# Reassigning the merge stage's gate and output products between the two weight/PSUM sets, with matching hand-over blocks in the neighbouring stages

A Trainium2 kernel in raw Bass, reviewed for correctness before it was run.

## The reference

~~~python
import jax, jax.numpy as jnp
from jax import lax
import numpy as np
D_MODEL = 1024
BATCH = 1
SEQ = 1024
DEPTH = 1
DEC_BATCH = 1
DEC_SEQ = 32
PAST_LEN = 512
CHUNK = 64
D_LRU = 1024
N_LRU_BLOCKS = 8
LRU_BLOCK = D_LRU // N_LRU_BLOCKS
CONV_WIDTH = 4
LRU_C = 8.0
N_RET_HEADS = 8
RET_QK_DIM = 128
RET_V_DIM = 128
D_RET_QK = N_RET_HEADS * RET_QK_DIM
D_RET_V = N_RET_HEADS * RET_V_DIM
ROPE_BASE = 10000.0
N_GROUPS = 4
EXPERTS_PER_GROUP = 8
N_EXPERTS = N_GROUPS * EXPERTS_PER_GROUP
TOP_K = 2
D_EXPERT = 512
MOE_BLOCK = 128
EPS = 1e-6
IN_WIDTHS = (D_LRU, D_LRU, D_RET_QK, D_RET_QK, D_RET_V, D_RET_V, D_MODEL, D_MODEL)
D_IN = sum(IN_WIDTHS)
kernel_name = "hybrid_rglru_retention_hmoe_stream_step"
def rms_norm(x, g):
    xf = x.astype(jnp.float32)
    y = xf * lax.rsqrt(jnp.mean(xf * xf, axis=-1, keepdims=True) + EPS)
    return (y * g.astype(jnp.float32)).astype(x.dtype)
def rope(x, pos):
    half = x.shape[-1] // 2
    inv = jnp.power(ROPE_BASE, -jnp.arange(half, dtype=jnp.float32) / half)
    ang = pos.astype(jnp.float32)[:, None] * inv[None, :]
    cos = jnp.cos(ang)[None, :, None, :]
    sin = jnp.sin(ang)[None, :, None, :]
    x1, x2 = x[..., :half], x[..., half:]
    return jnp.concatenate([x1 * cos - x2 * sin, x1 * sin + x2 * cos], axis=-1)
def lru_scan(a, b, h0):
    b = b.at[:, 0].add(a[:, 0] * h0)
    def comb(l, r):
        return (l[0] * r[0], r[0] * l[1] + r[1])
    _, h = lax.associative_scan(comb, (a, b), axis=1)
    return h
def retention(q, k, v, s0, chunk):
    B, L, H, DK = q.shape
    DV = v.shape[-1]
    nc = L // chunk
    log_g = jnp.log1p(-jnp.power(2.0, -5.0 - jnp.arange(H, dtype=jnp.float32)))
    idx = jnp.arange(chunk, dtype=jnp.float32)
    intra = jnp.exp(log_g[:, None, None] * jnp.abs(idx[:, None] - idx[None, :]))
    q_dec = jnp.exp(log_g[None, :] * (idx[:, None] + 1.0))
    k_dec = jnp.exp(log_g[None, :] * (chunk - 1.0 - idx[:, None]))
    chunk_dec = jnp.exp(log_g * chunk)
    qc = q.reshape(B, nc, chunk, H, DK)
    kc = k.reshape(B, nc, chunk, H, DK)
    vc = v.reshape(B, nc, chunk, H, DV)
    scores = jnp.einsum('bnihd,bnjhd->bnhij', qc, kc) * intra[None, None]
    o_intra = jnp.einsum('bnhij,bnjhe->bnihe', scores, vc)
    kv = jnp.einsum('bnjhd,bnjhe->bnhde', kc * k_dec[None, None, :, :, None], vc)
    def step(s, kv_n):
        return chunk_dec[None, :, None, None] * s + kv_n, s
    s_final, s_in = lax.scan(step, s0, jnp.moveaxis(kv, 1, 0))
    s_in = jnp.moveaxis(s_in, 0, 1)
    o_cross = jnp.einsum('bnihd,bnhde->bnihe', qc * q_dec[None, None, :, :, None], s_in)
    return (o_intra + o_cross).reshape(B, L, H, DV), s_final
def head_group_norm(o, g):
    mu = jnp.mean(o, axis=-1, keepdims=True)
    var = jnp.mean(jnp.square(o - mu), axis=-1, keepdims=True)
    return (o - mu) * lax.rsqrt(var + EPS) * g.astype(jnp.float32).reshape(N_RET_HEADS, RET_V_DIM)
def mixer(xn, pos, conv_state, lru_h0, ret_s0, chunk, w_in, conv_w, conv_b, lru_wa, lru_ba,
          lru_wx, lru_bx, lru_lambda, ret_gn_g, w_lru_o, w_ret_o, w_out):
    B, L, _ = xn.shape
    dt = xn.dtype
    f32 = jnp.float32
    split_idx = [int(s) for s in np.cumsum(IN_WIDTHS)[:-1]]
    proj = xn @ w_in
    lx, lg, q, k, v, rg, ga, gb = jnp.split(proj, split_idx, axis=-1)
    xp = jnp.concatenate([conv_state.astype(lx.dtype), lx], axis=1)
    xc = conv_b + sum(xp[:, j:j + L] * conv_w[j] for j in range(CONV_WIDTH))
    new_conv = xp[:, -(CONV_WIDTH - 1):]
    xb = xc.reshape(B, L, N_LRU_BLOCKS, LRU_BLOCK)
    r = jax.nn.sigmoid((jnp.einsum('blnc,ncd->blnd', xb, lru_wa).reshape(B, L, D_LRU) + lru_ba).astype(f32))
    i = jax.nn.sigmoid((jnp.einsum('blnc,ncd->blnd', xb, lru_wx).reshape(B, L, D_LRU) + lru_bx).astype(f32))
    log_a = -LRU_C * r * jax.nn.softplus(-lru_lambda.astype(f32))
    a = jnp.exp(log_a)
    mult = jnp.sqrt(-jnp.expm1(2.0 * log_a))
    mult = jnp.where((pos == 0)[None, :, None], 1.0, mult)
    hs = lru_scan(a, mult * i * xc.astype(f32), lru_h0.astype(f32))
    new_h = hs[:, -1]
    y_lru = (jax.nn.gelu(lg.astype(f32)) * hs).astype(dt) @ w_lru_o
    qh = rope(q.reshape(B, L, N_RET_HEADS, RET_QK_DIM).astype(f32), pos)
    kh = rope(k.reshape(B, L, N_RET_HEADS, RET_QK_DIM).astype(f32), pos) * (RET_QK_DIM ** -0.5)
    vh = v.reshape(B, L, N_RET_HEADS, RET_V_DIM).astype(f32)
    o, new_s = retention(qh, kh, vh, ret_s0.astype(f32), chunk)
    o = head_group_norm(o, ret_gn_g).reshape(B, L, D_RET_V)
    y_ret = (jax.nn.silu(rg.astype(f32)) * o).astype(dt) @ w_ret_o
    merged = jax.nn.sigmoid(ga.astype(f32)) * y_lru.astype(f32) + jax.nn.sigmoid(gb.astype(f32)) * y_ret.astype(f32)
    out = merged.astype(dt) @ w_out
    return out, new_conv, new_h, new_s
def hier_moe(x, w_rg, b_rg, w_re, b_re, w_gate, w_up, w_down):
    T = x.shape[0]
    dt = x.dtype
    f32 = jnp.float32
    g_logits = (x @ w_rg).astype(f32) + b_rg.astype(f32)
    g_prob = jax.nn.softmax(g_logits, axis=-1)
    _, grp = lax.top_k(g_logits, 1)
    g_top = jnp.take_along_axis(g_prob, grp, axis=1)[:, 0]
    e_logits = ((x @ w_re).astype(f32) + b_re.astype(f32)).reshape(T, N_GROUPS, EXPERTS_PER_GROUP)
    sel = jnp.take_along_axis(e_logits, grp[:, :, None], axis=1)[:, 0]
    e_prob = jax.nn.softmax(sel, axis=-1)
    topv, topi = lax.top_k(e_prob, TOP_K)
    topv = topv / jnp.sum(topv, axis=-1, keepdims=True)
    gate = g_top[:, None] * topv
    eid = grp * EXPERTS_PER_GROUP + topi
    A = T * TOP_K
    flat_e = eid.reshape(A)
    flat_tok = jnp.repeat(jnp.arange(T, dtype=jnp.int32), TOP_K)
    flat_w = gate.reshape(A)
    order = jnp.argsort(flat_e, stable=True)
    se = flat_e[order]
    counts = jnp.bincount(flat_e, length=N_EXPERTS)
    padded = (counts + MOE_BLOCK - 1) // MOE_BLOCK * MOE_BLOCK
    pad_end = jnp.cumsum(padded)
    pad_start = pad_end - padded
    start = jnp.cumsum(counts) - counts
    dest = pad_start[se] + jnp.arange(A, dtype=jnp.int32) - start[se]
    nb = (A + N_EXPERTS * (MOE_BLOCK - 1) + MOE_BLOCK - 1) // MOE_BLOCK
    P = nb * MOE_BLOCK
    row_tok = jnp.zeros((P,), jnp.int32).at[dest].set(flat_tok[order])
    row_w = jnp.zeros((P,), f32).at[dest].set(flat_w[order])
    block_e = jnp.minimum(jnp.searchsorted(pad_end, jnp.arange(nb) * MOE_BLOCK, side='right'), N_EXPERTS - 1)
    xbuf = x[row_tok].reshape(nb, MOE_BLOCK, x.shape[1])
    def block_fn(args):
        xb, e = args
        h = jax.nn.silu((xb @ w_gate[e]).astype(f32)) * (xb @ w_up[e]).astype(f32)
        return h.astype(dt) @ w_down[e]
    ybuf = lax.map(block_fn, (xbuf, block_e)).reshape(P, x.shape[1])
    out = jnp.zeros((T, x.shape[1]), f32).at[row_tok].add(ybuf.astype(f32) * row_w[:, None])
    return out.astype(dt)
def run_trunk(x, pos, conv_s, lru_s, ret_s, chunk, norm_mix_g, w_in, conv_w, conv_b, lru_wa, lru_ba,
              lru_wx, lru_bx, lru_lambda, ret_gn_g, w_lru_o, w_ret_o, w_out, norm_ffn_g,
              w_router_group, b_router_group, w_router_expert, b_router_expert,
              w_exp_gate, w_exp_up, w_exp_down, norm_final_g):
    B, L, D = x.shape
    convs, lrus, rets = [], [], []
    h = x
    for l in range(DEPTH):
        mix, c_new, h_new, s_new = mixer(
            rms_norm(h, norm_mix_g[l]), pos, conv_s[l], lru_s[l], ret_s[l], chunk,
            w_in[l], conv_w[l], conv_b[l], lru_wa[l], lru_ba[l], lru_wx[l], lru_bx[l],
            lru_lambda[l], ret_gn_g[l], w_lru_o[l], w_ret_o[l], w_out[l])
        h = h + mix
        ffn = hier_moe(rms_norm(h, norm_ffn_g[l]).reshape(B * L, D), w_router_group[l], b_router_group[l],
                       w_router_expert[l], b_router_expert[l], w_exp_gate[l], w_exp_up[l], w_exp_down[l])
        h = h + ffn.reshape(B, L, D)
        convs.append(c_new)
        lrus.append(h_new)
        rets.append(s_new)
    y = rms_norm(h, norm_final_g)
    return y, jnp.stack(convs), jnp.stack(lrus), jnp.stack(rets)
def setup_inputs(seed: int = 0) -> dict:
    key = jax.random.key(seed)
    ks = jax.random.split(key, 32)
    f32 = jnp.float32
    nrm = lambda k, shape, s: jax.random.normal(k, shape, f32) * s
    u = jax.random.uniform(ks[12], (DEPTH, D_LRU), f32, 0.9 ** (1.0 / LRU_C), 0.999 ** (1.0 / LRU_C))
    return {
        'x_prompt': nrm(ks[0], (BATCH, SEQ, D_MODEL), 1.0),
        'x_sample': nrm(ks[1], (DEC_BATCH, DEC_SEQ, D_MODEL), 1.0),
        'cache_conv': nrm(ks[2], (DEPTH, DEC_BATCH, CONV_WIDTH - 1, D_LRU), 1.0),
        'state_lru': nrm(ks[3], (DEPTH, DEC_BATCH, D_LRU), 0.5),
        'state_ret': nrm(ks[4], (DEPTH, DEC_BATCH, N_RET_HEADS, RET_QK_DIM, RET_V_DIM), 0.3),
        'norm_mix_g': 1.0 + nrm(ks[5], (DEPTH, D_MODEL), 0.02),
        'w_in': nrm(ks[6], (DEPTH, D_MODEL, D_IN), D_MODEL ** -0.5),
        'conv_w': nrm(ks[7], (DEPTH, CONV_WIDTH, D_LRU), CONV_WIDTH ** -0.5),
        'conv_b': nrm(ks[8], (DEPTH, D_LRU), 0.02),
        'lru_wa': nrm(ks[9], (DEPTH, N_LRU_BLOCKS, LRU_BLOCK, LRU_BLOCK), LRU_BLOCK ** -0.5),
        'lru_ba': nrm(ks[10], (DEPTH, D_LRU), 0.02),
        'lru_wx': nrm(ks[11], (DEPTH, N_LRU_BLOCKS, LRU_BLOCK, LRU_BLOCK), LRU_BLOCK ** -0.5),
        'lru_bx': nrm(ks[13], (DEPTH, D_LRU), 0.02),
        'lru_lambda': jnp.log(u) - jnp.log1p(-u),
        'ret_gn_g': 1.0 + nrm(ks[14], (DEPTH, D_RET_V), 0.02),
        'w_lru_o': nrm(ks[15], (DEPTH, D_LRU, D_MODEL), D_LRU ** -0.5),
        'w_ret_o': nrm(ks[16], (DEPTH, D_RET_V, D_MODEL), D_RET_V ** -0.5),
        'w_out': nrm(ks[17], (DEPTH, D_MODEL, D_MODEL), D_MODEL ** -0.5),
        'norm_ffn_g': 1.0 + nrm(ks[18], (DEPTH, D_MODEL), 0.02),
        'w_router_group': nrm(ks[19], (DEPTH, D_MODEL, N_GROUPS), D_MODEL ** -0.5),
        'b_router_group': nrm(ks[20], (DEPTH, N_GROUPS), 0.01),
        'w_router_expert': nrm(ks[21], (DEPTH, D_MODEL, N_EXPERTS), D_MODEL ** -0.5),
        'b_router_expert': nrm(ks[22], (DEPTH, N_EXPERTS), 0.01),
        'w_exp_gate': nrm(ks[23], (DEPTH, N_EXPERTS, D_MODEL, D_EXPERT), D_MODEL ** -0.5),
        'w_exp_up': nrm(ks[24], (DEPTH, N_EXPERTS, D_MODEL, D_EXPERT), D_MODEL ** -0.5),
        'w_exp_down': nrm(ks[25], (DEPTH, N_EXPERTS, D_EXPERT, D_MODEL), D_EXPERT ** -0.5),
        'norm_final_g': 1.0 + nrm(ks[26], (D_MODEL,), 0.02),
    }
def reference(x_prompt, x_sample, cache_conv, state_lru, state_ret, norm_mix_g, w_in, conv_w, conv_b,
              lru_wa, lru_ba, lru_wx, lru_bx, lru_lambda, ret_gn_g, w_lru_o, w_ret_o, w_out, norm_ffn_g,
              w_router_group, b_router_group, w_router_expert, b_router_expert,
              w_exp_gate, w_exp_up, w_exp_down, norm_final_g):
    B, L, _ = x_prompt.shape
    DB, DL, _ = x_sample.shape
    pos_p = jnp.arange(L, dtype=jnp.int32)
    conv0 = jnp.zeros((DEPTH, B, CONV_WIDTH - 1, D_LRU), x_prompt.dtype)
    lru0 = jnp.zeros((DEPTH, B, D_LRU), jnp.float32)
    ret0 = jnp.zeros((DEPTH, B, N_RET_HEADS, RET_QK_DIM, RET_V_DIM), jnp.float32)
    y_prompt, conv_prompt, lru_prompt, ret_prompt = run_trunk(
        x_prompt, pos_p, conv0, lru0, ret0, CHUNK, norm_mix_g, w_in, conv_w, conv_b, lru_wa, lru_ba,
        lru_wx, lru_bx, lru_lambda, ret_gn_g, w_lru_o, w_ret_o, w_out, norm_ffn_g,
        w_router_group, b_router_group, w_router_expert, b_router_expert,
        w_exp_gate, w_exp_up, w_exp_down, norm_final_g)
    pos_s = PAST_LEN + jnp.arange(DL, dtype=jnp.int32)
    y_sample, conv_sample, lru_sample, ret_sample = run_trunk(
        x_sample, pos_s, cache_conv, state_lru, state_ret, DL, norm_mix_g, w_in, conv_w, conv_b,
        lru_wa, lru_ba, lru_wx, lru_bx, lru_lambda, ret_gn_g, w_lru_o, w_ret_o, w_out, norm_ffn_g,
        w_router_group, b_router_group, w_router_expert, b_router_expert,
        w_exp_gate, w_exp_up, w_exp_down, norm_final_g)
    return (y_prompt, y_sample, conv_prompt, lru_prompt, ret_prompt, conv_sample, lru_sample, ret_sample)
_drawn_inputs = setup_inputs
def setup_inputs(seed=0):
    import zlib
    import numpy as np
    out = dict(_drawn_inputs(seed))
    spreads = {}
    factors = {'lru_ba': 8.0,
     'lru_bx': 7.033,
     'ret_gn_g': 3.101,
     'b_router_group': 5.128,
     'b_router_expert': 4.013,
     'norm_final_g': 2.79}
    for name, (base, spread) in spreads.items():
        noise = np.random.default_rng([zlib.crc32(name.encode()), seed]).standard_normal(out[name].shape)
        drawn = base * np.exp(spread * noise) if base else spread * noise
        out[name] = __import__('jax').numpy.asarray(drawn.astype(out[name].dtype))
    for name, factor in factors.items():
        out[name] = (out[name] * factor).astype(out[name].dtype)
    return out
~~~

## The kernel before

This version passed the check below.

Parts that the change does not touch are left out, as marked.

~~~python
from contextlib import ExitStack
import numpy as np
import concourse.bass as bass
from concourse import mybir
F32 = mybir.dt.float32
F32R = mybir.dt.float32r
U32 = mybir.dt.uint32
I32 = mybir.dt.int32
ALU = mybir.AluOpType
ACT = mybir.ActivationFunctionType
AX = mybir.AxisListType
ds = bass.ds
P = 128
D = 1024
KD = D // P
SEQ = 1024
DEC = 32
PAST = 512
T = SEQ + DEC
NT = SEQ // P
NTILE = NT + 1
CT = 3
CW = T // CT
CONV = 4
PAD = CONV - 1
XP = PAD + SEQ + PAD + DEC
XC = XP - PAD
S0 = SEQ + PAD
CHUNK = 64
HEADS = 8
GROUPS = 4
PER_GROUP = 8
E = GROUPS * PER_GROUP
FE = 512
KF = FE // P
CHUNK_W = 4 * FE
SLOTS = 96
ROUT = GROUPS + E
EPS = 1e-6
BIG = 3.0e38
PR_GMIX, PR_CONVW, PR_CONVB, PR_BA, PR_BX, PR_LAM, PR_GN, PR_LRU, PR_CACHE = 0, 8, 40, 48, 56, 64, 72, 80, 88
PR_N = 112
ST_CONVP, ST_CONVS, ST_LRUP, ST_LRUS = 0, 24, 48, 56
ST_N = 64
TB_COS = 0
TB_SIN = TB_COS + T
TB_MASK = TB_SIN + T
TB_QDEC = TB_MASK + HEADS * P
TB_KDEC = TB_QDEC + HEADS * P
TB_KDECS = TB_KDEC + HEADS
TB_GT = TB_KDECS + HEADS
TB_GS = TB_GT + HEADS
TB_N = TB_GS + HEADS
CN_ID = 0
CN_TRI = CN_ID + P
CN_ONE = CN_TRI + P
CN_IOTA = CN_ONE + P
CN_TOK = CN_IOTA + P
CN_N = CN_TOK + NTILE
NOWHERE = float(1 << 20)
LOG_TERMS = 9
# ... lines 62 to 108 left out
class Mixer:
    def __init__(self, nc, ctx, R):
        self.nc, self.passed = nc, R.passed
        sb = lambda n, s, d=F32: ctx.enter_context(nc.sbuf_tensor(n, s, d))
        sem = lambda n: R.spend(ctx.enter_context(nc.semaphore(f"job_{n}")))
# ... lines 114 to 127 left out
    def bank_set(self, ctx, s):
        return [ctx.enter_context(self.nc.psum_tensor(f"job_ps{s}{c}", [P, 512], F32)) for c in range(CT)]
class Jobs:
    def __init__(self, M, before):
        self.M, self.before = M, before
    def load(self, sp, s, turn, src):
        M, turn = self.M, turn + self.before
        if not (isinstance(turn, int) and turn == 0):
            wait_alone(sp, M.split_done[s], turn, M.passed)
        sp.dma_start(M.w_raw[s][:], src.rearrange("(k p) n -> p k n", p=P)).then_inc(M.raw_in[s], 16)
    def split(self, pool, s, turn):
        M, turn = self.M, turn + self.before
        pool.wait_ge(M.raw_in[s], turn * 16 + 16)
        if not (isinstance(turn, int) and turn == 0):
            wait_alone(pool, M.tile_done[s], turn * CT, M.passed)
        pool.tensor_copy(M.w_hi[s][:], M.w_raw[s][:]).then_inc(M.hi_done[s], 1)
        pool.wait_ge(M.hi_done[s], turn + 1)
        pool.tensor_tensor(M.w_lo[s][:], M.w_raw[s][:], M.w_hi[s][:].bitcast(F32),
                           ALU.subtract).then_inc(M.split_done[s], 1)
    def column(self, pe, s, turn, c, x_hi, x_lo, before_k=lambda k: None):
        M, turn = self.M, turn + self.before
        pe.wait_ge(M.split_done[s], turn + 1)
        if not (isinstance(turn, int) and turn == 0):
            pe.wait_ge(M.tile_free[s], turn * CT + (c + 1 - CT))
        cols = slice(c * CW, (c + 1) * CW)
        out = M.psum[s][c][:, 0:CW]
# ... lines 154 to 158 left out
        mm.then_inc(M.tile_done[s], 1)
    def product(self, pe, s, turn, x_hi, x_lo, after=lambda c: None):
        for c in range(CT):
            self.column(pe, s, turn, c, x_hi, x_lo)
            after(c)
    def tile_ready(self, eng, s, turn, c):
        eng.wait_ge(self.M.tile_done[s], (turn + self.before) * CT + c + 1)
    def tile_taken(self, eng, s, turn, c):
        eng.wait_ge(self.M.tile_free[s], (turn + self.before) * CT + c + 1)
    def taken(self, eng, s, turn):
        eng.wait_ge(self.M.tile_free[s], (turn + self.before) * CT + CT)
class Programs:
    def __init__(self, sync, gpsimd, tensor, scalar, vector):
        self.sync, self.gpsimd, self.tensor, self.scalar, self.vector = sync, gpsimd, tensor, scalar, vector
def normalise(nc, A, R, J, following):
    M = J.M
    RING = 4
    with ExitStack() as ctx:
        sb = lambda n, s, d=F32: ctx.enter_context(nc.sbuf_tensor(n, s, d))
        sem = lambda n: R.spend(ctx.enter_context(nc.semaphore(n)))
# ... lines 179 to 187 left out
        pt = [[ctx.enter_context(nc.psum_tensor(f"pt{b}{n}", [P, 4, P], F32)) for n in range(2)] for b in range(2)]
        pp = ctx.enter_context(nc.psum_tensor("pp", [P, 512], F32))
# ... lines 190 to 205 left out
        with nc.Block() as block:
            @block.sync
            def _(sp):
                def load(t):
                    b = t % RING
                    if t >= RING:
# ... lines 212 to 236 left out
            def _(act):
                act.wait_ge(eps_done, 1)
                def hi(t):
                    for m in range(2):
                        act.wait_ge(turned, 2 * t + m + 1)
                        act.activation(M.xn_hi[:, 4 * m:4 * m + 4, cols(t)], pt[t % 2][m][:, :, 0:n_rows(t)],
                                       ACT.Copy).then_inc(hi_done, 1)
                for t in range(NTILE):
                    b, n = t % RING, n_rows(t)
# ... lines 246 to 324 left out
def lru(nc, keep, A, R, J, following):
    M = J.M
    with ExitStack() as ctx:
        sb = lambda n, s, d=F32: ctx.enter_context(nc.sbuf_tensor(n, s, d))
        sem = lambda n: R.spend(keep.enter_context(nc.semaphore(f"lru_{n}")))
        psum = M.psum
        pg = [ctx.enter_context(nc.psum_tensor(f"lru_pg{g}", [P, 512], F32)) for g in range(2)]
# ... lines 332 to 354 left out
        CG = XC // CT
        CONV_STEPS = 5
        CHAIN_STEPS = 8
        LAST = KD - 1
        w_in = A["w_in"][0]
    def sync(sp):
        def gates(n):
            if n:
                sp.wait_ge(gate_done, n * (2 * CT))
            for g, name in enumerate(("lru_wa", "lru_wx")):
                sp.dma_start(wg[:, g, :], A[name][0, n, :, :]).then_inc(wg_in, 16)
        def load(s, n):
            J.load(sp, s, n, w_in[:, n * P + s * D:n * P + s * D + P] if n < KD else following[s])
        gates(0)
# ... lines 369 to 378 left out
    def tensor(pe):
        def gates(n, c):
# ... lines 381 to 383 left out
            for g in range(2):
                if n or c:
                    pe.wait_ge(gate_free[g], n * CT + c)
                pe.matmul(pg[g][:, 0:CG], wg[:, g, :], xc[:, c * CG:(c + 1) * CG],
                          start=True, stop=True).then_inc(gate_done, 1)
# ... lines 389 to 395 left out
    def scalar(act):
        def conv_input(n):
# ... lines 398 to 401 left out
            for c in range(CT):
# ... lines 403 to 405 left out
                if hi - lo < CW:
                    ins = act.activation(xp[:, PAD + S0:XP], psum[0][c][:, hi - lo:CW], ACT.Copy)
                ins.then_inc(M.tile_free[0], 1)
        def gelu(n):
            if n >= 2:
                act.wait_ge(u_done, n - 1)
            for c in range(CT):
                J.tile_ready(act, 1, n, c)
                act.activation(gl[n % 2][:, c * CW:(c + 1) * CW], psum[1][c][:, 0:CW],
                               ACT.Gelu_apprx_tanh).then_inc(M.tile_free[1], 1)
        def sigmoids(n):
            for c in range(CT):
                for g, (dst, bias) in enumerate(((r, PR_BA), (ig[n % 2], PR_BX))):
                    act.wait_ge(gate_done, n * (2 * CT) + 2 * c + g + 1)
                    act.activation(dst[:, c * CG:(c + 1) * CG], pg[g][:, 0:CG], ACT.Sigmoid,
                                   bias=R.par[:, n + bias:n + bias + 1]).then_inc(gate_free[g], 1)
        def decay(n):
            act.wait_ge(gate_free[0], n * CT + CT)
            if n:
                act.wait_ge(u_done, n)
# ... lines 426 to 439 left out
    def vector(dve):
        stage = R.stage[:].rearrange("p (j n) -> p j n", n=KD)
        def conv(n):
            st = Steps(dve, conv_step, n * CONV_STEPS)
            J.taken(dve, 0, n)
            if n:
                dve.wait_ge(gate_done, n * (2 * CT))
            w = lambda j: R.par[:, n + PR_CONVW + KD * j:n + PR_CONVW + KD * j + 1]
            st.link(dve.tensor_scalar(xc[:], xp[:, 0:XC], w(0), R.par[:, n + PR_CONVB:n + PR_CONVB + 1],
# ... lines 449 to 458 left out
        def mult(n):
# ... lines 460 to 462 left out
            dve.wait_ge(xc_done, n + 1)
            dve.wait_ge(gate_free[1], n * CT + CT)
            ch.did(dve.tensor_tensor(mu[:], a[:], a[:], ALU.mult))
            ch.link(dve.tensor_tensor(x[:], x[:], xc[:], ALU.mult))
# ... lines 467 to 502 left out
    p.u_hi_free, p.u_lo_free, p.late_k, p.after_first_gate = u_hi_free, u_lo_free, range(KD), lambda act: None
    return p
def merge(nc, keep, A, R, J, tag, gate_col, w_out_name, src, dst, following, before, pe_between=lambda pe, c: None,
          entry=None):
    M = J.M
    with ExitStack() as ctx:
        sb = lambda n, s, d=F32: ctx.enter_context(nc.sbuf_tensor(f"{tag}_{n}", s, d))
        sem = lambda n: R.spend(keep.enter_context(nc.semaphore(f"{tag}_{n}")))
        psum = M.psum
        u_hi = sb("u_hi", [P, KD, T], F32R)
        u_lo = sb("u_lo", [P, KD, T], F32R)
        sg, old = M.gate, M.spare
        u_hi_done = sem("u_hi_done")
        u_split = sem("u_split")
        m_done = sem("m_done")
        m_step = sem("m_step")
        m_stored = [sem(f"m_stored{b}") for b in range(2)]
        old_in = sem("old_in")
        w_gate = A["w_in"][0][:, gate_col * D:(gate_col + 1) * D]
        w_out = A[w_out_name][0]
    def all_stored(eng):
        for b in range(2):
            eng.wait_ge(m_stored[b], 16 * KD // 2)
    def sync(sp):
        def load(s, j):
            if j < KD:
                J.load(sp, s, j, (w_gate, w_out)[s][:, j * P:(j + 1) * P])
            elif following:
                J.load(sp, s, j, following[s])
        def load_old(j):
            if src is not None:
                sp.dma_start(old[:], src[j]).then_inc(old_in, 16)
        load(0, 1)
        load(1, 1)
        load(0, 2)
        if entry:
            entry(sp)
        load_old(0)
        for j in range(KD):
            if j:
                load(0, j + 2) if j + 2 <= KD else None
                load(1, j + 1)
            if j == KD - 2 and not following:
                sp.wait_ge(u_split, KD)
                for k in range(KD):
                    sp.dma_start(R.u[:, k * D:(k + 1) * D], A["w_out"][0][k * P:(k + 1) * P, :]).then_inc(R.w_out_in, 16)
            sp.wait_ge(m_done, j * CT + CT)
            sp.dma_start(dst[j], sg[j % 2][:]).then_inc(m_stored[j % 2], 16)
            if j + 1 < KD:
                load_old(j + 1)
    def gpsimd(pool):
        J.split(pool, 0, 1)
        for j in range(1, KD):
            if j + 1 < KD or following:
                J.split(pool, 0, j + 1)
            J.split(pool, 1, j)
        if following:
            J.split(pool, 1, KD)
    def tensor(pe):
        def split_of(k):
            pe.wait_ge(u_split, k + 1)
        J.product(pe, 0, 1, M.xn_hi, M.xn_lo, lambda c: pe_between(pe, c))
        for j in range(KD):
            J.column(pe, 1, j, 0, u_hi, u_lo, before_k=split_of if j == 0 else lambda k: None)
            for c in range(1, CT):
                J.column(pe, 1, j, c, u_hi, u_lo)
            if j + 2 < KD or (following and j + 2 == KD):
                J.product(pe, 0, j + 2, M.xn_hi, M.xn_lo)
    def scalar(act):
        def sigmoid(j):
            if j >= 2:
                act.wait_ge(m_stored[j % 2], 16 * (j // 2))
            for c in range(CT):
                J.tile_ready(act, 0, j, c)
                act.activation(sg[j % 2][:, c * CW:(c + 1) * CW], psum[0][c][:, 0:CW],
                               ACT.Sigmoid).then_inc(M.tile_free[0], 1)
        sigmoid(0)
        before.after_first_gate(act)
        for k in range(KD):
            before.u_hi_free(act, k)
            act.activation(u_hi[:, k, :], M.u[:, k, :], ACT.Copy).then_inc(u_hi_done, 1)
        for j in range(1, KD):
            sigmoid(j)
    def u_lo_part(dve, ks):
        for k in ks:
            before.u_lo_free(dve, k)
            dve.wait_ge(u_hi_done, k + 1)
            dve.tensor_tensor(u_lo[:, k, :], M.u[:, k, :], u_hi[:, k, :].bitcast(F32),
                              ALU.subtract).then_inc(u_split, 1)
    def vector(dve):
        u_lo_part(dve, before.late_k)
        for j in range(KD):
            m = sg[j % 2]
            for c in range(CT):
                cols = slice(c * CW, (c + 1) * CW)
                J.tile_taken(dve, 0, j, c)
                J.tile_ready(dve, 1, j, c)
                ins = dve.tensor_tensor(m[:, cols], psum[1][c][:, 0:CW], m[:, cols], ALU.mult)
                if src is None:
                    ins.then_inc(M.tile_free[1], 1)
                    J.tile_taken(dve, 1, j, c)
                    dve.sem_inc(m_done, 1)
                    continue
                ins.then_inc(M.tile_free[1], 1)
                J.tile_taken(dve, 1, j, c)
                if c == 0:
                    dve.wait_ge(old_in, j * 16 + 16)
                dve.tensor_tensor(m[:, cols], m[:, cols], old[:, cols], ALU.add).then_inc(m_done, 1)
    p = Programs(sync, gpsimd, tensor, scalar, vector)
    p.u_lo_part, p.all_stored = u_lo_part, all_stored
    p.last_product = lambda eng: J.tile_ready(eng, 1, KD - 1, CT - 1)
    return p
class Turns:
    ORDER = (("o", 0), ("o", 1), ("o", 2), ("vt", 0), ("vt", 1), ("vt", 2), ("ot", 0), ("ot", 1), ("kt", 0),
             ("ot", 2), ("kt", 1), ("kt", 2), ("kv", 0), ("kv", 1), ("kv", 2), ("sc", 0), ("sc", 1), ("sc", 2))
    def __init__(self, nc, ctx, keep, R):
        self.passed = R.passed
        self.bank = [ctx.enter_context(nc.psum_tensor(f"ret_turn{b}", [P, 4, P], F32)) for b in range(2)]
        self.free = [R.spend(keep.enter_context(nc.semaphore(f"ret_turn_free{b}"))) for b in range(2)]
        self.done = {s: R.spend(keep.enter_context(nc.semaphore(f"ret_{s}_done"))) for s, c in self.ORDER if c == 0}
    def at(self, kind, h, stage, c):
        have = {"first": ("vt", "kt", "sc", "kv"), "loop": self.done, "last": ("o", "ot")}
        places = lambda k: [(s, x, i % 2) for i, (s, x) in enumerate(self.ORDER) if s in have[k]]
        mine = places(kind)
        n = next(i for i, (s, x, _) in enumerate(mine) if (s, x) == (stage, c))
        bank = mine[n][2]
        before = sum(b == bank for _, _, b in mine[:n])
        if kind != "first":
            before += sum(b == bank for _, _, b in places("first"))
            before = (h - 1) * sum(b == bank for _, _, b in places("loop")) + before
        return bank, before
    def claim(self, pe, kind, h, stage, c):
        b, before = self.at(kind, h, stage, c)
        if not (isinstance(before, int) and before == 0):
            wait_alone(pe, self.free[b], before, self.passed)
        return self.bank[b]
    def ready(self, eng, kind, h, head, stage, c):
        wait_alone(eng, self.done[stage], head * 3 + c + 1, self.passed)
        b, _ = self.at(kind, h, stage, c)
        return self.bank[b], self.free[b]
    def taken(self, eng, kind, h, stage):
        for c in (1, 2):
            b, before = self.at(kind, h, stage, c)
# ... lines 646 to 648 left out
def retention(nc, keep, A, R, J, out_prompt, out_sample, following, earlier):
    M = J.M
    with ExitStack() as ctx:
        sb = lambda n, s, d=F32: ctx.enter_context(nc.sbuf_tensor(f"ret_{n}", s, d))
        sem = lambda n: R.spend(keep.enter_context(nc.semaphore(f"ret_{n}")))
# ... lines 654 to 656 left out
        k_f = sb("k_features", [P, T])
        v_f = sb("v_features", [P, T])
        half = sb("rotary_half", [P, T])
        tb = sb("tables", [P, TB_N])
# ... lines 661 to 676 left out
        stats_step = sem("stats_step")
        state_step = sem("state_step")
        scored = sem("scored")
        centred = sem("centred")
        sd_out = sem("sd_out")
        on_done = sem("on_done")
        u_done = sem("u_done")
        stored = sem("state_stored")
        w_in = A["w_in"][0]
        STATE_STEPS = NT + 1
        STATS_STEPS = 2 * NTILE + 1
        ROPE_STEPS = 7
        cols = lambda t: slice(t * P, (t + 1) * P) if t < NT else slice(SEQ, T)
        rows = lambda t: P if t < NT else DEC
        one = lambda ap: ap.rearrange("p o t -> p (o t)")
    def turn_to(pe, kind, step, stage, c, src, out_free):
        bank = turns.claim(pe, kind, step, stage, c)
        for t in tiles_of(c):
            n = rows(t)
            if out_free:
                ins = pe.transpose(bank[0:n, t % 4, :], src[:, cols(t)], R.ident[:])
            else:
                ins = pe.transpose(bank[:, t % 4, 0:n], src[0:n, t, :], R.ident[0:n, 0:n])
        ins.then_inc(turns.done[stage], 1)
    def sync(sp):
        def loads(h):
            for n, col in enumerate((4, 3, 2, 5)):
                J.load(sp, n % 2, h * 2 + n // 2, w_in[:, ds(h * P + col * D, P)])
        def store(h):
            sp.wait_ge(state_step, h * STATE_STEPS + STATE_STEPS)
            sp.dma_start(out_prompt[ds(h, 1)].rearrange("o d e -> (o d) e"), state[:, NT, :]).then_inc(stored, 16)
            sp.dma_start(out_sample[ds(h, 1)].rearrange("o d e -> (o d) e"), state[:, 0, :]).then_inc(stored, 16)
        J.load(sp, 0, 1, w_in[:, 2 * D:2 * D + P])
        earlier.last_product(sp)
        sp.dma_start(tb[:], A["const_tables"]).then_inc(table_in, 16)
        sp.dma_start(s_in[:], A["state_ret"][0, 0].rearrange("h d e -> d h e")).then_inc(table_in, 16)
        J.load(sp, 1, 1, w_in[:, 5 * D:5 * D + P])
        with sp.Fori(0, HEADS - 1) as h:
            loads(h + 1)
            store(h)
        for s in range(2):
            J.load(sp, s, HEADS * 2, following[s])
        store(HEADS - 1)
    def gpsimd(pool):
        with pool.Fori(0, HEADS) as h:
            for n in range(2, 6):
                J.split(pool, n % 2, h * 2 + n // 2)
    def tensor(pe):
        def output(kind, step, head, c):
# ... lines 726 to 729 left out
            for t in tiles_of(c):
                n = rows(t)
                out = bank[0:n, t % 4, :]
                ins = pe.matmul(out, pt[0:n, t, 0:n], v_t[0:n, t, :], start=True, stop=(t == 0))
                if 0 < t < NT:
                    ins = pe.matmul(out, q_f[:, cols(t)], state[:, t, :], start=False, stop=True)
                if t == NT:
                    ins = pe.matmul(out, q_f[:, cols(t)], one(s_in[:, ds(head, 1), :]),
                                    start=False, stop=True)
            ins.then_inc(turns.done["o"], 1)
        def out_turned(kind, step, head, c):
            if c == 0:
                pe.wait_ge(on_done, head + 1)
            turn_to(pe, kind, step, "ot", c, on, False)
        def v_turned(kind, h, c):
            if c == 0:
                J.taken(pe, 0, h * 2)
            turn_to(pe, kind, h, "vt", c, v_f, True)
        def k_turned(kind, h, c):
            if c == 0:
                pe.wait_ge(k_rot, h + 1)
            turn_to(pe, kind, h, "kt", c, k_f, True)
        def score(kind, h, c):
            if c == 0:
                pe.wait_ge(q_rot, h + 1)
            bank = turns.claim(pe, kind, h, "sc", c)
            for t in tiles_of(c):
                n = rows(t)
                ins = pe.matmul(bank[0:n, t % 4, 0:n], k_f[:, cols(t)], q_f[:, cols(t)],
                                start=True, stop=True)
            ins.then_inc(turns.done["sc"], 1)
        def state_share(kind, h, c):
            if c == 0:
                turns.taken(pe, kind, h, "vt")
                turns.taken(pe, kind, h, "kt")
            bank = turns.claim(pe, kind, h, "kv", c)
            for t in tiles_of(c):
# ... lines 767 to 769 left out
        def step_of(kind, h):
            def behind_q(c):
                if kind == "loop":
                    if c == 1:
                        out_turned(kind, h, h - 1, 1)
                    else:
                        out_turned(kind, h, h - 1, c)
                if c == 1:
# ... lines 778 to 788 left out
            J.product(pe, 1, h * 2, M.xn_hi, M.xn_lo, lambda c: v_turned(kind, h, c))
            J.product(pe, 0, h * 2 + 1, M.xn_hi, M.xn_lo, behind_q)
            J.product(pe, 1, h * 2 + 1, M.xn_hi, M.xn_lo, behind_gate)
        step_of("first", 0)
        pe.wait_ge(table_in, 32)
        with pe.Fori(1, HEADS) as h:
            step_of("loop", h)
        J.product(pe, 0, HEADS * 2, M.xn_hi, M.xn_lo, lambda c: output("last", HEADS, HEADS - 1, c))
    def last_turned(pe, c):
        if c == 1:
# ... lines 799 to 805 left out
    def scalar(act):
        def take(s, turn, dst, func, after=lambda c: None):
            for c in range(CT):
                J.tile_ready(act, s, turn, c)
                act.activation(dst[:, c * CW:(c + 1) * CW], psum[s][c][:, 0:CW], func).then_inc(M.tile_free[s], 1)
                after(c)
        def step_of(kind, h):
            def take_v_t(c):
                bank, free = turns.ready(act, kind, h, h, "vt", c)
                ts = tiles_of(c)
                n = rows(ts[0])
                act.activation(v_t[0:n, ts[0]:ts[-1] + 1, :], bank[0:n, 0:len(ts), :], ACT.Copy).then_inc(free, 1)
                if kind == "loop" and c == 1:
                    deviation(act, h - 1)
            def earlier(stage, steps=3):
                if kind == "loop":
                    act.wait_ge(turns.done[stage], h * 3)
            earlier("vt")
            take(0, h * 2, v_f, ACT.Copy)
            earlier("sc")
            earlier("o")
            take(1, h * 2, k_f, ACT.Copy, take_v_t)
            take(0, h * 2 + 1, q_f, ACT.Copy)
            earlier("kv")
            if kind == "first":
                act.wait_ge(table_in, 32)
            for c in range(3):
                bank, free = turns.ready(act, kind, h, h, "kt", c)
                ts = tiles_of(c)
                n = rows(ts[0])
                dec = tb[0:n, ds(h + (TB_KDEC if c < 2 else TB_KDECS), 1)]
                act.activation(k_t[0:n, ts[0]:ts[-1] + 1, :], bank[0:n, 0:len(ts), :], ACT.Copy,
                               scale=dec).then_inc(free, 1)
            if kind == "loop":
                act.wait_ge(u_done, h * 3)
            take(1, h * 2 + 1, srg, ACT.Silu)
        earlier.last_product(act)
        earlier.all_stored(act)
        act.wait_ge(init, 1)
        step_of("first", 0)
        with act.Fori(1, HEADS) as h:
            step_of("loop", h)
    def vector(dve):
        def centre(kind, step, head):
# ... lines 850 to 870 left out
        def gated(kind, step, head):
            J.taken(dve, 1, head * 2 + 1)
            for c in range(3):
# ... lines 874 to 881 left out
                dve.sem_inc(free, 1)
        def rotate(st, x, s, turn, done):
            J.taken(dve, s, turn)
            st.did(dve.tensor_tensor(half[64:128, :], x[0:64, :], tb[0:64, TB_SIN:TB_SIN + T], ALU.mult))
# ... lines 886 to 964 left out
def out_proj(nc, A, R, H, merged, xf_rows, h_rows):
    with ExitStack() as ctx:
        sb = lambda n, s, d=F32: ctx.enter_context(nc.sbuf_tensor(f"op_{n}", s, d))
        sem = lambda n: ctx.enter_context(nc.semaphore(f"op_{n}"))
        ps = lambda n, s: ctx.enter_context(nc.psum_tensor(f"op_{n}", s, F32))
        XR = 3
# ... lines 971 to 1005 left out
        with nc.Block() as block:
# ... lines 1007 to 1056 left out
            def _(pe):
                def project(t, half):
# ... lines 1059 to 1070 left out
                    mm.then_inc(out_done[half], 1)
                def turn(t):
                    b, n = t % 2, rows(t)
                    pe.wait_ge(xf_done, t + 1)
# ... lines 1075 to 1101 left out
            def _(act):
                def split(t):
                    b, n = t % 2, rows(t)
                    act.wait_ge(m_in[b], 16 * (t // 2) + 16)
                    if t >= 2:
                        act.wait_ge(out_done[1], t - 1)
                    act.activation(m_hi[b][:, :, 0:n], m_raw[b][:, :, 0:n], ACT.Copy).then_inc(m_hi_done, 1)
                def norm(t):
                    b, n = t % 2, rows(t)
# ... lines 1111 to 1122 left out
                    for m in range(2):
                        act.wait_ge(turned, t * 2 + m + 1)
                        act.activation(xf_t[:, 4 * m:4 * m + 4, 0:n], pt[m][:, :, 0:n], ACT.Copy).then_inc(xf_t_done, 1)
                    act.wait_ge(logit_done, t + 1)
                    act.activation(H.logits[0:n, t, :], pl[0:n, :], ACT.Copy).then_inc(logit_out, 1)
                def weights(ks):
                    act.wait_ge(R.w_out_in, 16 * KD)
                    for k in ks:
                        act.activation(w_hi[:, k, :], w_raw[k], ACT.Copy).then_inc(w_hi_done, 1)
                act.wait_ge(init, 1)
                weights(range(0, 3))
# ... lines 1134 to 1139 left out
            def _(dve):
                def split(t):
                    b, n = t % 2, rows(t)
                    dve.wait_ge(m_hi_done, t + 1)
# ... lines 1144 to 1174 left out
class Router:
    def __init__(self, nc, ctx, R, H):
        sb = lambda n, s, d=F32: ctx.enter_context(nc.sbuf_tensor(f"rt_{n}", s, d))
        sem = lambda n: ctx.enter_context(nc.semaphore(f"rt_{n}"))
# ... lines 1179 to 1209 left out
        bank = ctx.enter_context(nc.psum_tensor("rt_bank", [P, 512], F32))
# ... lines 1211 to 1315 left out
        def scalar(act):
            act.wait_ge(st_turned, 1)
            act.activation(H.small[:], pst, ACT.Copy).then_inc(self.st_out, 1)
            act.wait_ge(g_in, 1)
            act.activation(g_exp[:], g_exp[:], ACT.Exp).then_inc(exp_out, 1)
            act.wait_ge(d_in, 1)
            act.activation(ratio[:], ratio[:], ACT.Exp).then_inc(exp_out, 1)
        def scalar_weights(act):
            act.wait_ge(w_turned, 1)
            act.activation(H.w_slot[:], pw, ACT.Copy).then_inc(self.weights_out, 1)
            act.wait_ge(self.weights_out, 1)
        def tensor_weights(pe):
# ... lines 1328 to 1352 left out
class Chunks:
    RAW = 8
    SPLIT = 3
    ORDER = [(e, c) for s in range(E + 1)
             for e, cs in ((s, range(4)), (s - 1, (4, 5))) if 0 <= e < E for c in cs]
    AT = {ec: n for n, ec in enumerate(ORDER)}
# ... lines 1359 to 1361 left out
def experts(nc, A, R, H, xf_rows, h_rows, outs):
    with ExitStack() as ctx:
        sb = lambda n, s, d=F32: ctx.enter_context(nc.sbuf_tensor(f"ex_{n}", s, d))
        sem = lambda n: ctx.enter_context(nc.semaphore(f"ex_{n}"))
        ps = lambda n, s: ctx.enter_context(nc.psum_tensor(f"ex_{n}", s, F32))
        SPLIT, RAW, AT, N_CHUNKS = Chunks.SPLIT, Chunks.RAW, Chunks.AT, len(Chunks.ORDER)
# ... lines 1368 to 1370 left out
        XE, ROWS = 2, 4
# ... lines 1372 to 1389 left out
        LAST = E - 1
        router = Router(nc, ctx, R, H)
        osem = lambda n: ctx.enter_context(nc.semaphore(f"ov_{n}"))
# ... lines 1393 to 1404 left out
        fsem = lambda n: ctx.enter_context(nc.semaphore(f"fi_{n}"))
# ... lines 1406 to 1414 left out
        LAST_FIRST = [NT] + list(range(NT))
# ... lines 1416 to 1431 left out
        with nc.Block() as block:
# ... lines 1433 to 1470 left out
            def _(pool):
                def load(e):
                    b = e % XE
                    if e >= XE:
# ... lines 1475 to 1625 left out
            def _(act):
                def hi(e, c):
                    n = AT[e, c]
                    act.wait_ge(H.raw_in[n % RAW], 16 * (n // RAW) + 16)
                    if n >= SPLIT:
                        act.wait_ge(used, n - SPLIT + 1)
                    act.activation(w_hi[n % SPLIT][:], H.raw[n % RAW], ACT.Copy).then_inc(hi_done, 1)
                def x_part(e):
                    for m in range(2):
                        act.wait_ge(x_turned, 2 * e + m + 1)
                        act.activation(x_hi[:, 4 * m:4 * m + 4, :], px[m][:, :, 0:SLOTS], ACT.Copy).then_inc(x_hi_done, 1)
                def h_part(e):
                    act.wait_ge(h_turned, e + 1)
                    act.activation(h_hi[:], ph[:, :, 0:SLOTS], ACT.Copy).then_inc(h_hi_done, 1)
                def silu(e):
                    act.wait_ge(used, AT[e, 1] + 1)
# ... lines 1642 to 1681 left out
                def each(i):
                    def body(t, g, n):
                        act.wait_ge(ov_gu_done, g * 2)
                        for m in range(2):
                            act.wait_ge(ov_x_turned, g * 2 + m + 1)
                            act.activation(ov_x_t[:, 4 * m:4 * m + 4, 0:n], px[m][:, :, 0:n], ACT.Copy).then_inc(ov_x_out, 1)
                        act.wait_ge(ov_gu_done, g * 2 + 1)
                        act.wait_ge(ov_hid_done, g)
                        act.activation(sil[0:n, :], pg[0:n, :], ACT.Silu).then_inc(ov_silu_done, 1)
                        act.wait_ge(ov_h_turned, g + 1)
                        act.wait_ge(ov_y_done, g * 2)
                        act.activation(ov_hid_t[:, :, 0:n], ph[:, :, 0:n], ACT.Copy).then_inc(ov_h_out, 1)
                    over_tiles(act, i, body)
                start_at_one(act, (ov_x_out, 2), (ov_silu_done, 1), (ov_h_out, 1))
# ... lines 1696 to 1777 left out
class Resident:
    def __init__(self, nc, ctx):
        sb = lambda n, s, d=F32: ctx.enter_context(nc.sbuf_tensor(n, s, d))
        self.passed = ctx.enter_context(nc.semaphore("passed"))
# ... lines 1782 to 1788 left out
        self.w_out_in = ctx.enter_context(nc.semaphore("w_out_in"))
        self.lam_neg = sb("lam_neg", [P, 8])
        self.lam_pos = sb("lam_pos", [P, 8])
    def spend(self, sem):
        self.spent.append(sem)
        return sem
class Routed:
    def __init__(self, nc, ctx, R):
        sb = lambda n, s, d=F32: ctx.enter_context(nc.sbuf_tensor(f"h_{n}", s, d))
        self.more = sb("raw_more", [P, 4 * CHUNK_W])
        self.raw = [x[:, c * CHUNK_W:(c + 1) * CHUNK_W] for x in (R.u, self.more) for c in range(4)]
        self.raw_in = [ctx.enter_context(nc.semaphore(f"raw_in{c}")) for c in range(Chunks.RAW)]
# ... lines 1801 to 1805 left out
        self.w_over = sb("w_over", [P, NTILE, E])
        self.over = sb("over", [1, E + 1], I32)
def trunk_kernel(nc, A, outs):
    y_prompt, y_sample, conv_p, lru_p, ret_p, conv_s, lru_s, ret_s = outs
    merged_lru = nc.dram_tensor("merged_lru", (KD, P, T), F32).ap()
    merged = nc.dram_tensor("merged", (KD, P, T), F32).ap()
    h_rows = nc.dram_tensor("h_rows", (T, D), F32).ap()
    xf_rows = nc.dram_tensor("xf_rows", (T, D), F32).ap()
    with ExitStack() as ctx:
        R = Resident(nc, ctx)
        with ExitStack() as mixer:
            M = Mixer(nc, mixer, R)
            block = lambda name, col=0: A[name][0][:, col * D:col * D + P]
            normalise(nc, A, R, Jobs(M, 0), (block("w_in", 0), block("w_in", 1)))
            M.psum.append(M.bank_set(mixer, 1))
            ru = lru(nc, mixer, A, R, Jobs(M, 0), (block("w_in", 6), block("w_lru_o")))
            ml = merge(nc, mixer, A, R, Jobs(M, KD), "ml", 6, "w_lru_o", None, merged_lru,
                       (block("w_in", 4), block("w_in", 3)), ru)
            rt = retention(nc, mixer, A, R, Jobs(M, 2 * KD), ret_p[0, 0], ret_s[0, 0],
                           (block("w_in", 7), block("w_ret_o")), ml)
            mr = merge(nc, mixer, A, R, Jobs(M, 2 * KD + 2 * HEADS), "mr", 7, "w_ret_o", merged_lru, merged, None, rt,
                       rt.last_turned, rt.spare_free)
            rt.next_split = mr.u_lo_part
            stages = (ru, ml, rt, mr)
            with nc.Block() as program:
                @program.sync
                def _(sp):
                    for stage in stages:
                        stage.sync(sp)
                    rt.all_stored(sp)
                    mr.all_stored(sp)
                @program.gpsimd
                def _(pool):
                    for stage in stages:
                        stage.gpsimd(pool)
# ... lines 1841 to 1852 left out
        H = Routed(nc, ctx, R)
        out_proj(nc, A, R, H, merged, xf_rows, h_rows)
        experts(nc, A, R, H, xf_rows, h_rows, (y_prompt, y_sample, conv_p, lru_p, conv_s, lru_s))
_INS = ["x_prompt", "x_sample", "cache_conv", "state_lru", "state_ret", "norm_mix_g", "w_in", "conv_w", "conv_b",
        "lru_wa", "lru_ba", "lru_wx", "lru_bx", "lru_lambda", "ret_gn_g", "w_lru_o", "w_ret_o", "w_out", "norm_ffn_g",
        "w_router_group", "b_router_group", "w_router_expert", "b_router_expert", "w_exp_gate", "w_exp_up",
        "w_exp_down", "norm_final_g"]
_OUTS = [(1, SEQ, D), (1, DEC, D), (1, 1, PAD, D), (1, 1, D), (1, 1, HEADS, P, P),
         (1, 1, PAD, D), (1, 1, D), (1, 1, HEADS, P, P)]
def kernel(**inputs):
# ... lines 1863 to 1871 left out
    for name, a in [(n, inputs[n]) for n in _INS] + [("w_chunks", chunks), ("const_tables", tables), ("const_small", small)]:
        a = _np.ascontiguousarray(a)
        arrays[f"in_{name}"] = a
        A[name] = nc.dram_tensor(f"in_{name}", a.shape, mybir.dt.from_np(a.dtype), kind="ExternalInput").ap()
    outs = [nc.dram_tensor(f"out_{i}", shape, F32, kind="ExternalOutput").ap() for i, shape in enumerate(_OUTS)]
# ... lines 1877 to 1880 left out
~~~

## The change

In `merge`, the gate products and the output products now take different slots of the two weight/PSUM sets. Gate 0 stays on set 0, the other gates run on set 1, and the output products follow on set 0, except the last one without `following`, which runs on set 1. Gate 1 therefore no longer waits for gate 0's PSUM tiles to be emptied, and its weights can be fetched and split by the preceding stage. The hand-over is adapted: the preceding stage loads gate 1's block as its second `following`, and the first retention head takes its V product from set 1 through `v_at`.

~~~diff
--- before.py
+++ after.py
@@ -522,27 +522,30 @@
         w_out = A[w_out_name][0]
     def all_stored(eng):
         for b in range(2):
             eng.wait_ge(m_stored[b], 16 * KD // 2)
+    gate_at = lambda j: (1, j - 1) if j else (0, 0)
+    out_at = lambda j: (0, j + 1) if j < KD - 1 or following else (1, KD - 1)
     def sync(sp):
-        def load(s, j):
+        def load_gate(j):
             if j < KD:
-                J.load(sp, s, j, (w_gate, w_out)[s][:, j * P:(j + 1) * P])
+                J.load(sp, *gate_at(j), w_gate[:, j * P:(j + 1) * P])
             elif following:
-                J.load(sp, s, j, following[s])
+                J.load(sp, 1, j - 1, following[j - KD])
+        def load_out(j):
+            J.load(sp, *out_at(j), w_out[:, j * P:(j + 1) * P])
         def load_old(j):
             if src is not None:
                 sp.dma_start(old[:], src[j]).then_inc(old_in, 16)
-        load(0, 1)
-        load(1, 1)
-        load(0, 2)
+        load_out(0)
+        load_gate(2)
+        load_out(1)
         if entry:
             entry(sp)
         load_old(0)
         for j in range(KD):
-            if j:
-                load(0, j + 2) if j + 2 <= KD else None
-                load(1, j + 1)
+            load_gate(j + 3) if j + 3 <= KD + 1 else None
+            load_out(j + 2) if j + 2 < KD else None
             if j == KD - 2 and not following:
                 sp.wait_ge(u_split, KD)
                 for k in range(KD):
                     sp.dma_start(R.u[:, k * D:(k + 1) * D], A["w_out"][0][k * P:(k + 1) * P, :]).then_inc(R.w_out_in, 16)
@@ -550,33 +553,35 @@
             sp.dma_start(dst[j], sg[j % 2][:]).then_inc(m_stored[j % 2], 16)
             if j + 1 < KD:
                 load_old(j + 1)
     def gpsimd(pool):
-        J.split(pool, 0, 1)
-        for j in range(1, KD):
-            if j + 1 < KD or following:
-                J.split(pool, 0, j + 1)
-            J.split(pool, 1, j)
-        if following:
-            J.split(pool, 1, KD)
+        for j in range(KD):
+            J.split(pool, *out_at(j))
+            if j + 2 < KD:
+                J.split(pool, *gate_at(j + 2))
+            elif following:
+                J.split(pool, 1, j + 1)
     def tensor(pe):
         def split_of(k):
             pe.wait_ge(u_split, k + 1)
-        J.product(pe, 0, 1, M.xn_hi, M.xn_lo, lambda c: pe_between(pe, c))
+        J.product(pe, *gate_at(1), M.xn_hi, M.xn_lo, lambda c: pe_between(pe, c))
         for j in range(KD):
-            J.column(pe, 1, j, 0, u_hi, u_lo, before_k=split_of if j == 0 else lambda k: None)
+            J.column(pe, *out_at(j), 0, u_hi, u_lo, before_k=split_of if j == 0 else lambda k: None)
             for c in range(1, CT):
-                J.column(pe, 1, j, c, u_hi, u_lo)
-            if j + 2 < KD or (following and j + 2 == KD):
-                J.product(pe, 0, j + 2, M.xn_hi, M.xn_lo)
+                J.column(pe, *out_at(j), c, u_hi, u_lo)
+            if j + 2 < KD:
+                J.product(pe, *gate_at(j + 2), M.xn_hi, M.xn_lo)
+            elif following and j + 2 == KD:
+                J.product(pe, 1, KD - 1, M.xn_hi, M.xn_lo)
     def scalar(act):
         def sigmoid(j):
             if j >= 2:
                 act.wait_ge(m_stored[j % 2], 16 * (j // 2))
+            s, turn = gate_at(j)
             for c in range(CT):
-                J.tile_ready(act, 0, j, c)
-                act.activation(sg[j % 2][:, c * CW:(c + 1) * CW], psum[0][c][:, 0:CW],
-                               ACT.Sigmoid).then_inc(M.tile_free[0], 1)
+                J.tile_ready(act, s, turn, c)
+                act.activation(sg[j % 2][:, c * CW:(c + 1) * CW], psum[s][c][:, 0:CW],
+                               ACT.Sigmoid).then_inc(M.tile_free[s], 1)
         sigmoid(0)
         before.after_first_gate(act)
         for k in range(KD):
             before.u_hi_free(act, k)
@@ -592,26 +597,24 @@
     def vector(dve):
         u_lo_part(dve, before.late_k)
         for j in range(KD):
             m = sg[j % 2]
+            s, turn = out_at(j)
             for c in range(CT):
                 cols = slice(c * CW, (c + 1) * CW)
-                J.tile_taken(dve, 0, j, c)
-                J.tile_ready(dve, 1, j, c)
-                ins = dve.tensor_tensor(m[:, cols], psum[1][c][:, 0:CW], m[:, cols], ALU.mult)
+                J.tile_taken(dve, *gate_at(j), c)
+                J.tile_ready(dve, s, turn, c)
+                dve.tensor_tensor(m[:, cols], psum[s][c][:, 0:CW], m[:, cols], ALU.mult).then_inc(M.tile_free[s], 1)
+                J.tile_taken(dve, s, turn, c)
                 if src is None:
-                    ins.then_inc(M.tile_free[1], 1)
-                    J.tile_taken(dve, 1, j, c)
                     dve.sem_inc(m_done, 1)
                     continue
-                ins.then_inc(M.tile_free[1], 1)
-                J.tile_taken(dve, 1, j, c)
                 if c == 0:
                     dve.wait_ge(old_in, j * 16 + 16)
                 dve.tensor_tensor(m[:, cols], m[:, cols], old[:, cols], ALU.add).then_inc(m_done, 1)
     p = Programs(sync, gpsimd, tensor, scalar, vector)
     p.u_lo_part, p.all_stored = u_lo_part, all_stored
-    p.last_product = lambda eng: J.tile_ready(eng, 1, KD - 1, CT - 1)
+    p.last_product = lambda eng: J.tile_ready(eng, *out_at(KD - 1), CT - 1)
     return p
 class Turns:
     ORDER = (("o", 0), ("o", 1), ("o", 2), ("vt", 0), ("vt", 1), ("vt", 2), ("ot", 0), ("ot", 1), ("kt", 0),
              ("ot", 2), ("kt", 1), ("kt", 2), ("kv", 0), ("kv", 1), ("kv", 2), ("sc", 0), ("sc", 1), ("sc", 2))
@@ -688,8 +691,10 @@
         ROPE_STEPS = 7
         cols = lambda t: slice(t * P, (t + 1) * P) if t < NT else slice(SEQ, T)
         rows = lambda t: P if t < NT else DEC
         one = lambda ap: ap.rearrange("p o t -> p (o t)")
+    def v_at(kind, h):
+        return (0, h * 2) if kind == "loop" else (1, -1)
     def turn_to(pe, kind, step, stage, c, src, out_free):
         bank = turns.claim(pe, kind, step, stage, c)
         for t in tiles_of(c):
             n = rows(t)
@@ -742,9 +747,9 @@
                 pe.wait_ge(on_done, head + 1)
             turn_to(pe, kind, step, "ot", c, on, False)
         def v_turned(kind, h, c):
             if c == 0:
-                J.taken(pe, 0, h * 2)
+                J.taken(pe, *v_at(kind, h))
             turn_to(pe, kind, h, "vt", c, v_f, True)
         def k_turned(kind, h, c):
             if c == 0:
                 pe.wait_ge(k_rot, h + 1)
@@ -820,9 +825,9 @@
             def earlier(stage, steps=3):
                 if kind == "loop":
                     act.wait_ge(turns.done[stage], h * 3)
             earlier("vt")
-            take(0, h * 2, v_f, ACT.Copy)
+            take(*v_at(kind, h), v_f, ACT.Copy)
             earlier("sc")
             earlier("o")
             take(1, h * 2, k_f, ACT.Copy, take_v_t)
             take(0, h * 2 + 1, q_f, ACT.Copy)
@@ -1817,13 +1822,13 @@
             M = Mixer(nc, mixer, R)
             block = lambda name, col=0: A[name][0][:, col * D:col * D + P]
             normalise(nc, A, R, Jobs(M, 0), (block("w_in", 0), block("w_in", 1)))
             M.psum.append(M.bank_set(mixer, 1))
-            ru = lru(nc, mixer, A, R, Jobs(M, 0), (block("w_in", 6), block("w_lru_o")))
+            ru = lru(nc, mixer, A, R, Jobs(M, 0), (block("w_in", 6), A["w_in"][0][:, 6 * D + P:6 * D + 2 * P]))
             ml = merge(nc, mixer, A, R, Jobs(M, KD), "ml", 6, "w_lru_o", None, merged_lru,
                        (block("w_in", 4), block("w_in", 3)), ru)
             rt = retention(nc, mixer, A, R, Jobs(M, 2 * KD), ret_p[0, 0], ret_s[0, 0],
-                           (block("w_in", 7), block("w_ret_o")), ml)
+                           (block("w_in", 7), A["w_in"][0][:, 7 * D + P:7 * D + 2 * P]), ml)
             mr = merge(nc, mixer, A, R, Jobs(M, 2 * KD + 2 * HEADS), "mr", 7, "w_ret_o", merged_lru, merged, None, rt,
                        rt.last_turned, rt.spare_free)
             rt.next_split = mr.u_lo_part
             stages = (ru, ml, rt, mr)
~~~

## The check

The check is the build for the chip, then a run in the instruction-level simulator with its race detector on. The run must end, and the outputs must be finite and agree with the reference within bounds. The ways it can end:

A. it passes
B. a data race: two accesses to the same memory (SBUF, PSUM or DRAM) that nothing orders, a PSUM bank conflict among them
C. a semaphore race: a wait that different increments can meet, or an increment or clear that is not ordered with a wait and can change what the wait sees
D. deadlock or hang: instructions wait on each other for ever, whether the build finds the cycle, the simulator stops, or the run times out
E. NaN or inf turns up in an output or on the way
F. wrong values: finite, but they differ from the reference by more than the check allows
G. a read of memory that was never written or still holds another tile's data, or an access out of bounds
H. the build refuses the kernel: no space, an operand or instruction that the hardware rules do not allow, or a check of the builder such as low-precision accumulation
I. the chip stops the program with an error

## The review, before the run

**Slot map.** With `following` (`ml`):
- Set 0 holds gate 0 at turn 0 and out j at turn j+1, so out 7 is at turn 8.
- Set 1 holds gates 1–7 at turns 0–6, V at turn 7 and K at turn 8.

Retention has `before = 2*KD`, so V is `(1, -1)`, K is `(1, 0)` and Q is `(0, 1)`. These match `v_at`, `take(1, h * 2, ...)` and the existing loads. Without `following` (`mr`), set 0 ends with out 6 at turn 7. Set 1 holds gates 1–7 at turns 0–6 and then out 7 at turn 7. Every turn is loaded, split and multiplied exactly once.

**Weight blocks.** `6 * D + P:6 * D + 2 * P` and its `7 * D` twin are gate 1's columns. Safe.

**Deadlock.**
- The pool splits (0,1),(1,1),(0,2),(1,2)…, and PE consumes them in the same order after gate 1.
- SP at iteration j waits for splits (1,j+1) and (0,j+2). These need gate j+1 and out j, both of which precede store j anyway.
- `sigmoid(j)` needs store j-2.
- In the `ml` tail, PE runs out 6, V, out 7, K, and the pool order agrees.

No cycle found.

**Raw and split weights.** `load` still waits on `split_done` of the previous turn, and `split` on `tile_done`. Safe.

**Retention entry.** `last_product` now names `(0, 8)`, the last reader of `u_hi` and `u_lo`. ACT also waits `earlier.all_stored(act)` before its first take. DVE's frees of out 7 on set 0 therefore precede ACT's frees of Q.

**`tile_free` with two producers.** This semaphore counts three tiles per turn, and PE waits per column: `turn * CT + (c + 1 - CT)`. That count names a particular tile only if the increments have a fixed order. Increments on the compute instructions of one in-order engine give that; a change of engine needs its own ordering. The old code changed engine only at stage boundaries, where `u_split` or `all_stored` ordered it. The new map has these changes:
- Set 0, gate 0 (ACT) to out 0 (DVE). Out 0's first column waits `u_split`, which follows `u_hi_done`, which ACT issues after all of `sigmoid(0)`. Ordered.
- Set 0, out 7 of `ml` (DVE) to Q (ACT). Ordered by `all_stored`.
- Set 1 in `mr`, gate 7 at `(1, 6)` (ACT) to out 7 at `(1, 7)` (DVE). Nothing comparable is found here.

**That last change in numbers**, counting from the base of `mr` on set 1. Gate 7's frees by ACT are 19, 20, 21, and out 7's frees by DVE are nominally 22, 23, 24.
- PE column (1,7,0) waits only for 19. DVE at j=7, c=0 waits `tile_taken(1, 6, 0)`, also 19, and `tile_ready(1, 7, 0)`. It then multiplies and increments `tile_free[1]`.
- No wait so far covers ACT's frees of gate 7 columns 1 and 2. ACT has no later instruction in `mr` that feeds this path.
- PE's wait for column (1,7,1) is ≥ 20. ACT c0 plus ACT c1 meets it, and so does ACT c0 plus DVE out 7 c0.
- PE's wait for column (1,7,2), ≥ 21, has the same ambiguity. In the wrong case PE overwrites `psum[1][c]` before ACT has read gate 7 from it.

DVE's own next wait, `J.tile_taken(dve, s, turn, c)` at ≥ 22, needs all four increments. It protects DVE's later columns, but it comes after the increment and does not protect PE.

In practice ACT probably finishes gate 7 while PE works through out 6, so values should come out right. The order is one of timing only, which is what a detector working on ordering objects to.

**`sg` and `old` reuse.** The `m_stored` waits, `m_done` and `old_in` are unchanged in meaning. Safe.

**Numerics, shapes, space.** The products and tile shapes are the same, and nothing new is allocated. Safe.

**Least trust:** `out_at(KD - 1) = (1, KD - 1)` in the stage without `following`, through `tile_free[1]`.

Chances: A 30%, B 8%, C 54%, D 4%, E 0.5%, F 1.5%, G 1%, H 0.5%, I 0.5%.

Forecast: C.

## The result

The version failed with a semaphore race.

~~~text
SemaphoreRace: DVE (I-7314) increments semaphore 111:job_tile_free1 from 117 to 118 and is not ordered after PE (I-5765)'s wait for it >= 116, which can be met by Activation (I-6361) (incremented it to 116) and also by this update: on hardware the wait may pass after either.
~~~

## The repair

A later version passed the same check. Against the failing version:

~~~diff
--- before.py
+++ after.py
@@ -595,19 +595,19 @@
             dve.tensor_tensor(u_lo[:, k, :], M.u[:, k, :], u_hi[:, k, :].bitcast(F32),
                               ALU.subtract).then_inc(u_split, 1)
     def vector(dve):
         u_lo_part(dve, before.late_k)
         for j in range(KD):
             m = sg[j % 2]
             s, turn = out_at(j)
             for c in range(CT):
                 cols = slice(c * CW, (c + 1) * CW)
-                J.tile_taken(dve, *gate_at(j), c)
+                J.tile_taken(dve, *gate_at(j), c if gate_at(j)[0] != s else CT - 1)
                 J.tile_ready(dve, s, turn, c)
                 dve.tensor_tensor(m[:, cols], psum[s][c][:, 0:CW], m[:, cols], ALU.mult).then_inc(M.tile_free[s], 1)
                 J.tile_taken(dve, s, turn, c)
                 if src is None:
                     dve.sem_inc(m_done, 1)
                     continue
                 if c == 0:
                     dve.wait_ge(old_in, j * 16 + 16)
                 dve.tensor_tensor(m[:, cols], m[:, cols], old[:, cols], ALU.add).then_inc(m_done, 1)
~~~

## Why

**The fault.** In `merge` without `following` (stage `mr`), the change puts gate 7 and output 7 on the same set, one turn apart:
- `gate_at = lambda j: (1, j - 1) if j else (0, 0)` gives gate 7 at (1, 6).
- `out_at = lambda j: (0, j + 1) if j < KD - 1 or following else (1, KD - 1)` gives output 7 at (1, 7).

ACT frees gate 7's tiles, and DVE frees output 7's. Both increment `M.tile_free[1]`, and PE's waits on it read only a total.

**The arithmetic.** `mr` has `before` = `2 * KD + 2 * HEADS` = 32, so set 1 starts at 32 × 3 = 96.
- ACT's three frees of gate 7 (turn 38) bring the count to 115, 116 and 117.
- DVE's frees of output 7 (turn 39) are nominally 118, 119 and 120.
- PE's wait before output column c is `turn * CT + (c + 1 - CT)` = 39 × 3 + c − 2. That is 115, 116 and 117 for c = 0, 1 and 2.

The wait for ≥ 116 in the message is therefore column 1 of output 7. The Activation update to 116 is gate 7's tile 1. The DVE update from 117 to 118 is output 7's tile 0.

**Why they are unordered.** DVE's trip j = 7, c = 0 waits `J.tile_taken(dve, *gate_at(j), c)`, which is ≥ 115, and `J.tile_ready(dve, s, turn, c)`, which says PE has finished output column 0. Neither covers ACT's frees of gate tiles 1 and 2.

A permitted order is this:
1. ACT frees tile 0 (115).
2. PE computes output column 0.
3. DVE multiplies and increments to 116.
4. PE's wait for 116 passes while ACT has not yet read gate 7 from `psum[1][1]`.

In the run the count was already 117 when DVE incremented, so ACT had come first. The checker objected because no line forces that order. The wait for ≥ 117 before column 2 has the same weakness by the same count, though the message does not name it.

**Why other hand-overs did not trip.** On set 0, gate 0 (ACT) is followed by output 0 (DVE). DVE reaches output 0 only after PE has waited for every `u_split`. Those follow `u_hi_done`, and ACT raises that after `sigmoid(0)`. With `following`, all outputs are on set 0 and gates 1 to 7 are on set 1, so trip 7 has no clash.

**The repair.** The one changed line waits `c if gate_at(j)[0] != s else CT - 1`. At j = 7 in `mr` both sets are 1, so DVE waits for 117 before its first multiply. Its first increment then comes only after all three of ACT's. The waits for 116 and 117 can now be met only by ACT's increments, each made after its tile is read. This cures the fault and does not merely silence the check. It adds no cycle, because `sigmoid(7)` waits on the store of trip 5, not on DVE's trip 7.

The condition also holds at j = 0 in both merges, where gate 0 and output 0 share set 0. There the stronger wait only repeats an order that already existed. In all other trips the wait is unchanged.

**Not settled.** The evidence does not show whether any real timing would let DVE overtake ACT.

## On a chip

It could do harm on a chip: if ACT were late between gate 7's first two tiles, PE could overwrite `psum[1][1]` under ACT's read, and a wrong gate could reach the output. This rests on the code's count and on the Trainium skill's page "PSUM — Partial Sum Buffer", which says the hardware does not arbitrate two engines on one bank and quadrant at the same moment, but raises an error and mostly returns wrong data to the reader. In the run shown, ACT's increments came first, so nothing shows that the harm is likely.

## The review in hindsight

The forecast was right, and so was the cause. The deciding step was to list every place where a set's `tile_free` changes its incrementing engine and ask of each what orders the old engine before the new one. Gate 0 to output 0 and `ml` to retention were each closed by a named wait. Gate 7 to output 7 in `mr` was not.

The count then settled it: "ACT c0 plus ACT c1 meets it, and so does ACT c0 plus DVE out 7 c0." The review's 20, with the stage's base of 96 added, is the 116 of the message.

The review also saw that DVE's wait at ≥ 22 comes after the increment and cannot protect PE. It correctly kept likely timing apart from order.

## What to carry to other kernels

When work moves between shared slots, list for each counting semaphore which engine makes each increment, and look at every turn where that engine changes. A wait for a total shows that one particular increment has happened only if the other increments cannot reach that total without it. For a new engine's first increment, check what orders it after the old engine's last one, not merely after the tile it needs itself. Check end cases such as the last trip of a stage with no successor, where the slot map differs from the regular trips.
